# A change to a kernel

A Trainium2 kernel in raw Bass. Each change is traced through the code before it is run; then its result is given, and at the end why.

## The inputs

From the reference program:

~~~python
D_MODEL = 1024
BATCH = 1
SEQ = 256
DEPTH = 2
HEAD_DIM = 64
HG_HEADS = 4
HG_WIDTH = HG_HEADS * HEAD_DIM
HG_CHUNK = 64
ATT_HEADS = 8
ATT_KV_HEADS = 2
ATT_WIDTH = ATT_HEADS * HEAD_DIM
ATT_KV_WIDTH = ATT_KV_HEADS * HEAD_DIM
WINDOW = 128
ROPE_THETA = 10000.0
SG_GROUPS = 4
SG_WIDTH = SG_GROUPS * HEAD_DIM
SG_CHUNK = 128
MIX_WIDTH = HG_WIDTH + ATT_WIDTH + SG_WIDTH
IN_SPLITS = (HG_WIDTH, HG_WIDTH, HG_WIDTH, HG_WIDTH,
             ATT_WIDTH, ATT_KV_WIDTH, ATT_KV_WIDTH,
             SG_WIDTH, SG_WIDTH)
IN_WIDTH = sum(IN_SPLITS)
D_FF = 2816
PLE_DIM = 256
N_NORMS = 8
EPS = 1e-6
MASK_VALUE = -1e30
LB_FLOOR = 1e-30
N_META = 16
N_A_LAYERS = DEPTH // 2
N_B_LAYERS = DEPTH - N_A_LAYERS
CONV_W = 3
N_HEADS = 8
QK_NOPE_DIM = 128
QK_ROPE_DIM = 64
V_DIM = 128
Q_RANK = 384
KV_RANK = 256
Q_BLOCK = 128
N_GROUPS = 8
EXPERTS_PER_GROUP = 8
N_EXPERTS = N_GROUPS * EXPERTS_PER_GROUP
TOP_K_IN_GROUP = 2
D_EXPERT = 256
EXPERT_BLOCK = 128
NORM_EPS = 1e-6
def setup_inputs(seed=0):
    out = dict(first_inputs(seed))
    for name, value in second_inputs(seed + 1).items():
        if name != "x":
            out[name + "_2"] = value
    return out
def setup_inputs(seed=0):
    import zlib
    import numpy as np
    out = dict(_drawn_inputs(seed))
    spreads = {}
    factors = {'attn_sinks': 4.041,
     'norm_mix_g_2': 3.59,
     'norm_ffn_g_2': 3.805,
     'kv_norm_g_2': 8.0,
     'ckv_norm_g_2': 8.0,
     'cq_norm_g_2': 8.0,
     'final_norm_g_2': 2.827}
    for name, (base, spread) in spreads.items():
        noise = np.random.default_rng([zlib.crc32(name.encode()), seed]).standard_normal(out[name].shape)
        drawn = base * np.exp(spread * noise) if base else spread * noise
        out[name] = __import__('jax').numpy.asarray(drawn.astype(out[name].dtype))
    for name, factor in factors.items():
        out[name] = (out[name] * factor).astype(out[name].dtype)
    return out
~~~

## The kernel

This version passes the check below. Parts that the changes do not touch are left out, as marked.

~~~python
from contextlib import ExitStack
import numpy as np
import concourse.bass as bass
from concourse import mybir
F32 = mybir.dt.float32
I32 = mybir.dt.int32
ALU = mybir.AluOpType
ACT = mybir.ActivationFunctionType
AX = mybir.AxisListType
P = 128
D = 1024
KD = D // P
# ... lines 13 to 18 left out
UNIT = 6144
PART = UNIT // 3
D_FF = 2816
FF_UNITS = D_FF // 256
FT = D_FF // P
HD = 64
LN_FLOOR = float(np.log(np.float32(1e-30)))
NG = 8
NE = 64
BLK = 32
TOPK = 2
GROUP = SLOTS
MAX_BLOCKS = NE + (T2 * TOPK) // BLK
MAX_GROUPS = -(-MAX_BLOCKS // GROUP)
DE = 256
Q_RANK = 384
KV_RANK = 256
ROPE2 = 64
NH2 = 8
TWO_PI = 2.0 * np.pi
C1 = 6.28125
C2 = float(np.float32(TWO_PI - C1))
C3 = float(np.float32(TWO_PI - C1 - np.float64(np.float32(C2))))
ROUND = 1.5 * 2.0 ** 23
LEVELS = [64, 32, 16, 8, 4, 2, 1, 0]
def const_table():
    p = np.arange(P)[:, None].astype(np.float64)
    c = np.arange(P)[None, :].astype(np.float64)
    parts, at, n = [], {}, 0
    def put(name, a):
        nonlocal n
        a = np.ascontiguousarray(np.broadcast_to(a, (P, a.shape[1]))).astype(np.float32)
        at[name] = (n, a.shape[1])
        parts.append(a)
        n += a.shape[1]
    put("ident", (p == c))
    put("ones", np.ones((P, P)))
    put("minus_half", np.full((P, 8), -0.5))
    put("before", (p < c))
    neg = -1e30
    put("upto", (p <= c))
    put("window", np.concatenate([np.where(c > p, 0, neg), np.where(c <= p, 0, neg)], 1))
    key = np.arange(T2)[None, :]
    first, parts, first_n, n = parts, [], n, 0
    put("causal0", np.where(key <= META + p, 0, neg))
    put("causal1", np.where(key <= META + P + p, 0, neg))
    put("causal2", np.where(key[:, :META] <= p, 0, neg))
    put("iota", np.broadcast_to(c, (P, P)))
    put("block_starts", np.broadcast_to(BLK * (1 + np.arange(8))[None], (P, 8)))
    put("valid", np.concatenate([np.ones((P, 2)), (p < META)], 1))
    put("fold", (p % 32 == c[:, :META]))
    second, parts, second_n, n = parts, first, n, first_n
    inv = np.float32(10000.0) ** (-np.arange(32, dtype=np.float32) / np.float32(32))
    put("inv_freq", inv[None])
    put("spare", np.zeros((P, 96)))
    masks = []
    for s in LEVELS:
        if s:
            node = (p // (2 * s)) == (c // (2 * s))
            masks.append(node & (p % (2 * s) < s) & (c % (2 * s) >= s))
        else:
            masks.append(p == c)
    put("levels", np.concatenate(masks, 1))
    return np.concatenate(parts, 1), np.concatenate(second, 1), at
CONSTS, CONSTS2, CONST_AT = const_table()
NCONST = CONSTS.shape[1]
NCONST2 = CONSTS2.shape[1]
CONST_FIRST = 2 * P + 8
SECOND = ("causal0", "causal1", "causal2", "iota", "block_starts", "valid", "fold")
ROWS2 = ["norm_mix_g_2", "norm_ffn_g_2", "kv_norm_g_2", "ckv_norm_g_2", "cq_norm_g_2", "conv_w_2",
         "hgrn_lb_logits"]
def expert_parts(gate, up, down):
# ... lines 91 to 97 stand in the diff
    return np.ascontiguousarray(np.concatenate([w[:, 0:256], heads, w[:, 768:1024]], 1))
def by_partition(w, k):
    return np.ascontiguousarray(w.reshape(k, P, -1).transpose(1, 0, 2).reshape(P, -1))
def mla_parts(dkv, dq, ukv, uq):
    rope = dkv[:, KV_RANK:]
    down = np.concatenate([dkv[:, :KV_RANK], rope, rope], 1)
    heads = uq.reshape(Q_RANK, NH2, P + ROPE2)
    up = np.concatenate([x.reshape(Q_RANK, -1) for x in (heads[:, :, :P], heads[:, :, P:])], 1)
    return by_partition(down, KD), by_partition(dq, KD), by_partition(ukv, 2), by_partition(up, 3)
def rope_rows():
    inv = np.float32(10000.0) ** (-np.arange(0, ROPE2, 2, dtype=np.float32) / np.float32(ROPE2))
    ang = (np.arange(T2, dtype=np.float32)[None, :] * inv[np.arange(P) % 32][:, None]).astype(np.float32).astype(np.float64)
    sign = np.where(np.arange(P) % ROPE2 < 32, -1.0, 1.0)[:, None]
    return np.concatenate([np.cos(ang), np.sin(ang) * sign], 1).astype(np.float32)
def row_starts(shapes):
    at, n = {}, 0
    for name in ROWS2:
        at[name] = n
        n += int(np.prod(shapes[name])) // P
    return at, n
ARENA = 16128
LEVELS_AT = CONST_AT["levels"][0]
assert CONST_AT["upto"][0] == LEVELS_AT - 512
class Semaphores:
    def __init__(self, sem):
        self.const_loaded = sem("const_loaded")
        self.small_loaded = sem("small_loaded")
        self.h_loaded = sem("h_loaded")
        self.gl_ready = sem("gl_ready")
        self.h_half = sem("h_half")
        self.h_turned = sem("h_turned")
        self.xT_act = sem("xT_act")
        self.xT_vec = sem("xT_vec")
        self.h_sq = sem("h_sq")
        self.diag_ready = sem("diag_ready")
        self.r_done = sem("r_done")
        self.y_done = sem("y_done")
        self.y_sq = sem("y_sq")
        self.rows_loaded = sem("rows_loaded")
        self.pad = sem("pad")
        self.h_upd = sem("h_upd")
        self.ms_ready = sem("ms_ready")
        self.rstd_ready = sem("rstd_ready")
        self.square_done = sem("square_done")
        self.xn_ready = sem("xn_ready")
        self.xn_turned = sem("xn_turned")
        self.xT_ready = sem("xT_ready")
        self.router_loaded = sem("router_loaded")
        self.pe_step = sem("pe_step")
        self.vec_step = sem("vec_step")
        self.act_step = sem("act_step")
        self.routed = sem("routed")
        self.sums_ready = sem("sums_ready")
        self.first_ahead_loaded = sem("first_ahead_loaded")
        self.second_ahead_loaded = sem("second_ahead_loaded")
        self.rows_ready = sem("rows_ready")
        self.prod_done = sem("prod_done")
        self.prod_taken = sem("prod_taken")
        self.p1_copied = sem("p1_copied")
        self.silu_ready = sem("silu_ready")
        self.hidden_ready = sem("hidden_ready")
        self.hid_turned = sem("hid_turned")
        self.hidT_ready = sem("hidT_ready")
        self.down_ready = sem("down_ready")
        self.down_done = sem("down_done")
        self.y_parts = sem("y_parts")
        self.y_made = sem("y_made")
        self.tail_taken = sem("tail_taken")
        self.qf_done = sem("qf_done")
        self.z_done = sem("z_done")
# ... lines 168 to 242 left out
def build(nc, A, out):
    ctx = ExitStack()
    with ctx:
# ... lines 246 to 252 left out
        h = sb("h", [P, 3, D])
        xn = sb("xn", [P, 3, D])
# ... lines 255 to 260 left out
        rows = sb("rows", [P, 4, D])
# ... lines 262 to 299 left out
        def take(at, shape):
# ... lines 301 to 305 left out
            elif len(shape) == 3:
                v = v.rearrange("p (a b c) -> p a b c", a=shape[0], b=shape[1])
            elif len(shape) == 4:
# ... lines 309 to 341 left out
        sgm = take(0, [2, D])
# ... lines 343 to 346 left out
        def first_tables(pool):
# ... lines 348 to 363 left out
            for k, dst, quarter in ((k1, rope_sin, 0.0), (k2, rope_cos, np.pi / 2)):
# ... lines 365 to 372 left out
                if k is k1:
# ... lines 374 to 405 left out
        def part_of(u0, q):
            return ring[:, (u0 + q // 3) % SLOTS, PART * (q % 3):PART * (q % 3 + 1)]
        def counted(use, slot):
            return 48 * use + (16, 32, 48, 48)[slot]
        def part_arrived(engine, l, u0, q):
# ... lines 411 to 414 left out
            elif use == slot == 0 and q == 1:
                engine.wait_ge(S.first_ahead_loaded, 16)
            elif use == 0 and q == 3 and slot == 1:
# ... lines 418 to 427 left out
        def cols(name, n, first=0):
            return gT2[:, G2[name] + first:G2[name] + first + n]
        def several(name, n):
            return [[ctx.enter_context(nc.semaphore(f"moe{i}_{name}{j}")) for j in range(n)] for i in range(DEPTH)]
        slot_free = [ctx.enter_context(nc.semaphore(f"slot_free{j}")) for j in range(SLOTS)]
        gu_loaded, gu_used = several("gu_loaded", 2), several("gu_used", 2)
        HALF = KD // 2
        LAST_BANK = (6, 0, 2)
        M = [MoeSemaphores(lambda name: ctx.enter_context(nc.semaphore(f"moe{i}_{name}"))) for i in range(DEPTH)]
        cb = take(0, [2, 2, T2])
        zp = take(1088, [2, T2 + 2])
        cy = take(1636, [2, T2])
        convT = take(2180, [KD, T2])
        rb3, rb3sq = arena[:, 4400:4400 + T2], arena[:, 4672:4672 + T2]
        diag3 = take(4944, [3, P])
        strips = take(5328, [2, 512])
        conv_out_a = take(6352, [10, 512])
        conv_out_b = rowsf[:, 1024:4096].rearrange("p (k n) -> p k n", k=6)
        def conv_out(n, k):
            if n == 0:
                return conv_out_a[:, k, :]
            return conv_out_a[:, 8 + k, :] if k < 2 else conv_out_b[:, k - 2, :]
        wr = take(15552, [KD, NG + NE])
        gk = small[:, 32:40]
        earlier = arena[:, 1092:1100]
        r8 = [take(800 + 24 * i, [3, 8]) for i in range(10)]
        r1 = [arena[:, 1044 + 4 * i:1047 + 4 * i] for i in range(12)]
        e1, e2 = [take(1100 + 192 * i, [3, NE]) for i in range(2)]
        e12 = take(1100, [2, 3, NE])
        tab = take(1868, [2, 3, NE])
        rank6, slot6, over6, extra6 = [arena[:, 3280 + 6 * i:3286 + 6 * i].rearrange("p (a t) -> p a t", a=2) for i in range(4)]
        thr = take(2252, [NE, 8])
        nextra, xend, xstart, first_slot, extra_slot = [arena[:, 2764 + 64 * i:2828 + 64 * i] for i in range(5)]
        dg = arena[:, 8800:8864]
        endcol = arena[:, 3148:3149]
        cmpe = arena[:, 3152:3184]
        eid = arena[:, 3184:3280].bitcast(I32)
        ng = arena[:, 3150:3151].bitcast(I32)
        ng_last = arena[:, 3151:3152].bitcast(I32)
        pos = arena[:, 3304:3310]
        cmpk = arena[:, 3140:3148]
        ngf = arena[:, 3149:3150]
        oh1, onehot = take(3312, [3, P]), take(3696, [3, P])
        xgT = take(4400, [KD, P])
        sl = arena[:, 4080:4336]
        hid2 = arena[:, 11456:11712]
        hidT = take(5936, [2, P])
        ysb = arena[:, 6704:7728]
        weightsT = arena[:, 7728:7728 + T2]
        weights_, weights1 = take(8000, [3, P]), take(8400, [3, P])
        wgt = {i: arena[:, 8864 + 4 * i:8867 + 4 * i] for i in range(2)}
        def chunks_of(v):
            return [v[:, 512 * q:512 * q + 512] for q in range(v.shape[1] // 512)]
        ringf = ring[:, :, :].rearrange("p s w -> p (s w)")
        def ring_parts(n, j0, j1):
            return ringf[:, (GROUP * n + j0) * PART:(GROUP * n + j1) * PART]
        class Place:
            def __init__(self, *pieces):
                self.pieces = pieces
                self.chunks = [c for v in pieces for c in chunks_of(v)]
                assert len(self.chunks) == PART // 512
            def first(self, x):
                return 512 * sum(len(chunks_of(v)) for v in self.pieces[:x])
        RING = [[Place(ring_parts(n, j, j + 1)) for j in range(GROUP)] for n in range(3)]
        WHOLE = [Place(arena[:, 11712:11712 + PART]), Place(rowsf[:, 1024:1024 + PART]), Place(arena[:, 8896:8896 + PART]),
                 Place(xT[:, :, :].rearrange("p k t -> p (k t)")[:, 0:PART])]
        BITS = [Place(const[:, LEVELS_AT:LEVELS_AT + 1024], sgw[:, :, :].rearrange("p g t -> p (g t)"), arena[:, 10944:11456]),
                Place(mixed_rows[:, 0:1024], const[:, LEVELS_AT - 512:LEVELS_AT], rowsf[:, 3072:3584]),
                Place(rowsf[:, 3584:4096], arena[:, 0:512], arena[:, 5424:5936], arena[:, 6192:6704]),
                Place(arena[:, 13760:15296], arena[:, 15552:16064])]
        META_ROWS = Place(h[:, 2, :], xn[:, 2, :])
        ROUTING = Place(arena[:, 576:576 + PART])
        ALONE = [[ROUTING], [META_ROWS, ROUTING]]
        WRITTEN = (7, 3)
# ... lines 502 to 511 stand in the diff
                return ALONE[i][j]
            return quad(i, g, n)[j]
        def signal_of(i, g, n):
            if g == 1:
                return (S.first_ahead_loaded, S.second_ahead_loaded, unit_loaded[0])[n]
            if g % 2 == 0 and 0 < g < WRITTEN[i]:
                return unit_loaded[n + 1]
            return (gu_loaded[i][0], gu_loaded[i][1], M[i].dn_loaded)[n]
        def loads_of(i, g, n):
            if g == 0:
                return 2
            if (g, n) == (1, 2):
                return 1 + sum(len(v.pieces) for v in ALONE[i])
            v = quad(i, g, n)
            return 1 if v in RING else sum(len(u.pieces) for u in v)
        def landed_tables():
            at = {id(unit_loaded[x]): counted(16, x) for x in range(SLOTS)}
            at.update({id(S.first_ahead_loaded): 16, id(S.second_ahead_loaded): 16})
            table = {}
            for i in range(DEPTH):
                for g in range(WRITTEN[i]):
                    for n in range(3):
                        sem = id(signal_of(i, g, n))
                        at[sem] = at.get(sem, 0) + 16 * loads_of(i, g, n)
                        table[i, g, n] = at[sem]
            ahead = [[at[id((gu_loaded[i][0], gu_loaded[i][1], M[i].dn_loaded)[n])] + 16 * (1 - WRITTEN[i]) for n in range(3)]
                     for i in range(DEPTH)]
            return table, ahead
        LANDED, SURPLUS = landed_tables()
        rope_rows_ = take(0, [2, T2])
        rsb, ksb, qsb = [arena[:, 544 + T2 * i:544 + T2 * (i + 1)] for i in range(3)]
        latsq = take(1360, [5, T2])
        ropetmp = take(2720, [2, 2, T2])
        ckvT = take(3808, [2, T2])
        cqT = take(4352, [3, T2])
        krT = arena[:, 5296:5296 + T2]
        qrT = take(5568, [NH2 // 2, T2])
        val = take(6656, [3, NH2 * P])
        diagm = take(9728, [3, P])
        knT, qnT = xT2, xT
        prob = [take(at, [2, T2]) for at in (10064, 10608, 11152, 0)]
        probT = [take(at, [2, 3, P]) for at in (544, 1312, 2720, 3488)]
        eps_ms = small[:, 192:195]
        STEPS = [(t, p) for t in range(2) for p in range(4)]
        NS = len(STEPS)
        Q = slice(META, T2)
        PROBS0, OUT0, PAIR0 = 2 * DEPTH, 2 * DEPTH, 3 * DEPTH
        def bank_set(s):
            return 2 * (s % 2 if s < 4 else (s - 2) % 3)
        def keys(t):
            return {0: (META + P, [0, 2]), 1: (T2, [0, 1, 2])}[t]
        def parts_of(i, n, e, count):
            return A["expert_parts"][i, n][:, bass.ds(e, count), :].rearrange("p e w -> p (e w)")
        def ring_load(sp, i, g, n, j0=0, j1=GROUP):
            loaded = signal_of(i, g, n)
            place = RING.index(quad(i, g, n))
            return sp.dma_start(ring_parts(place, j0, j1), parts_of(i, n, g * GROUP + j0, j1 - j0)).then_inc(loaded, 16)
        def place_load(sp, i, g, n, j, xs=None):
            place = home(i, g, n, j)
            src, loaded = parts_of(i, n, g * GROUP + j, 1), signal_of(i, g, n)
            for x in range(len(place.pieces)) if xs is None else xs:
                at, v = place.first(x), place.pieces[x]
                sp.dma_start(v, src[:, at:at + v.shape[1]]).then_inc(loaded, 16)
        def mla_weights(sp, groups):
            def load(n, dst, src, pieces):
                w = src.shape[1] // pieces
                for i in range(pieces):
                    sp.dma_start(dst[:, w * i:w * (i + 1)], src[:, w * i:w * (i + 1)]).then_inc(S_mla[n], 16)
            for half in range(2):
                sp.wait_ge(gu_used[0][half], groups * GROUP)
            load(0, ringf[:, 8192:8192 + 3072], A["mla_dkv"], 2)
# ... lines 583 to 586 left out
            load(3, ring_parts(2, 3, 4)[:, 0:1536], A["mla_uq"][:, 3072:4608], 1)
# ... lines 588 to 619 left out
        def mla_pe(pe):
# ... lines 621 to 628 left out
            uq = [ringf[:, 4096:5632], ringf[:, 5632:7168], ring_parts(2, 3, 4)[:, 0:1536]]
# ... lines 630 to 675 left out
            def q_rope(pair):
                if pair >= 2:
                    pe.wait_ge(S.mla_roped, pair - 1)
                for k in range(3):
                    last = mm(PS[:, 6 + pair % 2, Q], lhsT=uq[k][:, D + pair * P:D + (pair + 1) * P], rhs=cqT[:, k, Q],
# ... lines 681 to 692 left out
            def scores(s):
# ... lines 694 to 699 left out
                elif s == 4:
                    pe.wait_ge(S.mla_copied, MLA_ITEMS)
                elif s > 4:
# ... lines 703 to 946 left out
        def second_weights(sp, load):
            bcu = A["conv_w_in_2"][0].rearrange("(k p) f -> p k f", p=P)
            for i in range(4):
                v = ring[:, i, :].rearrange("p (s k f) -> p s k f", s=3, k=KD)
                load(16, i, [(v[:, s], bcu[:, :, s * D + 256 * i:s * D + 256 * (i + 1)]) for s in range(3)])
            w = A["conv_w_out_2"][0].rearrange("(k p) f -> p k f", p=P)
            sp.wait_ge(S.h_upd, 9)
            for a, b in ((0, 3), (3, 6), (6, 8)):
                sp.dma_start(conv_out_a[:, a:b], w[:, a:b, 0:512]).then_inc(S.final_loaded, 16)
            sp.dma_start(conv_out_a[:, 8:10], w[:, 0:2, 512:1024]).then_inc(S.final_loaded, 16)
            for a, b in ((2, 5), (5, 8)):
                sp.dma_start(conv_out_b[:, a - 2:b - 2], w[:, a:b, 512:1024]).then_inc(S.final_loaded, 16)
            groups = experts(sp, 0)
            mla_weights(sp, groups)
            experts(sp, 1)
        def experts(sp, i):
            if i == 0:
                place_load(sp, 0, 1, 0, 0)
                place_load(sp, 0, 1, 1, 3, (0,))
                place_load(sp, 0, 1, 1, 0, (0, 1))
                place_load(sp, 0, 1, 1, 1, (0, 1))
                sp.wait_ge(slot_free[0], 1)
                ring_load(sp, 0, 0, 0, 0, 3)
                sp.wait_ge(slot_free[1], 1)
                ring_load(sp, 0, 0, 0, 3, 4)
                ring_load(sp, 0, 0, 1, 0, 2)
                sp.wait_ge(slot_free[2], 1)
                ring_load(sp, 0, 0, 1, 2, 4)
                ring_load(sp, 0, 0, 2, 0, 1)
                sp.wait_ge(slot_free[3], 1)
                ring_load(sp, 0, 0, 2, 1, 4)
                sp.wait_ge(S.pe_step, 1)
                place_load(sp, 0, 1, 0, 1)
                place_load(sp, 0, 1, 0, 2)
                place_load(sp, 0, 1, 1, 0, (2,))
                place_load(sp, 0, 1, 1, 1, (2,))
                place_load(sp, 0, 1, 1, 2)
            else:
                sp.wait_ge(slot_free[2], 2)
                ring_load(sp, 1, 0, 0, 0, 2)
                sp.wait_ge(slot_free[3], 2)
                ring_load(sp, 1, 0, 0, 2, 4)
                ring_load(sp, 1, 0, 2, 3, 4)
                sp.wait_ge(S.mla_scores, NS)
                place_load(sp, 1, 1, 0, 1)
                place_load(sp, 1, 1, 1, 1, (2,))
                place_load(sp, 1, 1, 1, 2, (2,))
                sp.wait_ge(S.mla_probs_turned, NS)
                place_load(sp, 1, 1, 1, 2, (1,))
                place_load(sp, 1, 1, 1, 0, (2,))
                sp.wait_ge(S.mla_pv, NS)
                place_load(sp, 1, 1, 1, 2, (3,))
                place_load(sp, 1, 1, 0, 2)
                sp.wait_ge(slot_free[0], 2)
                ring_load(sp, 1, 0, 1, 0, 2)
                sp.wait_ge(slot_free[1], 2)
                ring_load(sp, 1, 0, 1, 2, 4)
                sp.wait_ge(S.pe_step, 5)
            place_load(sp, i, 1, 1, 3, (1,))
            place_load(sp, i, 1, 0, 3)
            def part_used(g, n):
                if n < 2:
                    sp.wait_ge(gu_used[i][n], GROUP * (g + 1))
                else:
                    sp.wait_ge(M[i].dn_used, 2 * GROUP * (g + 1))
            for q in range(5, 3 * WRITTEN[i] + 3):
                g, n = q // 3, q % 3
                before = max(p for p in range(q) if quad(i, p // 3, p % 3) is quad(i, g, n))
                part_used(before // 3, before % 3)
                if q == 5:
# ... lines 1017 to 1023 stand in the diff
                    ring_load(sp, i, g, n)
            with sp.Fori(WRITTEN[i] + 1, STATIC) as g:
                for n, loaded in enumerate((gu_loaded[i][0], gu_loaded[i][1], M[i].dn_loaded)):
                    if n < 2:
                        sp.wait_ge(gu_used[i][n], g * GROUP)
                    else:
                        sp.wait_ge(M[i].dn_used, g * 2 * GROUP)
                    sp.dma_start(ring_parts(n, 0, GROUP), parts_of(i, n, g * GROUP, GROUP)).then_inc(loaded, 16)
            sp.wait_ge(S.routed, i + 1)
            groups = sp.value_load(ng[0:1, 0:1], min_val=NE // GROUP, max_val=MAX_GROUPS)
            final = sp.value_load(ng_last[0:1, 0:1], min_val=NE // GROUP - 1, max_val=MAX_GROUPS - 1)
            def fetched(g, in_halves):
                es = [sp.value_load(eid[0:1, bass.ds(g * GROUP + j, 1)], min_val=0, max_val=NE - 1) for j in range(GROUP)]
                for half in range(2):
                    sp.wait_ge(gu_used[i][half], g * GROUP)
                    for j in range(GROUP):
                        sp.dma_start(ring_parts(half, j, j + 1), parts_of(i, half, es[j], 1)).then_inc(gu_loaded[i][half], 16)
                sp.wait_ge(M[i].dn_used, g * 2 * GROUP)
                if not in_halves:
                    for j in range(GROUP):
                        sp.dma_start(ring_parts(2, j, j + 1), parts_of(i, 2, es[j], 1)).then_inc(M[i].dn_loaded, 16)
# ... lines 1045 to 1053 stand in the diff
            return groups
        def second_pool(pool, rstd, power):
            for r in range(28, 34):
                rstd(r, 3)
            for t in range(2):
                power(34 + t, rs[:, t:t + 1], ms[:, t:t + 1], 1)
        H2_HALF = {1: 0, 2: 5, 3: 10, 4: 14}
        H2_TURNED = {0: 0, 1: 5, 2: 10, 3: 15}
        H2T_ACT = {0: 0, 1: 3, 2: 6, 3: 10}
        H2T_VEC = {0: 0, 1: 2, 2: 4, 3: 9}
        def h2_copied(b, turned_at, t, n, bank, gain):
            act = nc.scalar
            act.wait_ge(S.h2_turned, H2_TURNED[b] + turned_at)
            for k in range(4):
                last = act.activation(xT[:, 4 * n + k, xcol(t)], PS[:, bank, k * P:(k + 1) * P], ACT.Copy,
                                      scale=gain[:, 4 * n + k:4 * n + k + 1])
            last.then_inc(S.h2T_act, 1)
        def h2_square(b, half_at, t, n):
            act = nc.scalar
            if half_at is not None:
                act.wait_ge(S.h2_half, H2_HALF[b] + half_at)
            pr, c = (META, slice(0, D)) if t == 2 else (P, slice(512 * n, 512 * n + 512))
            return act.activation(xn[0:pr, t, c], h[0:pr, t, c], ACT.Square, scale=1.0 / 32, accum_out=ssq[0:pr, n, t:t + 1])
        def meta_copied(dve, b, turned_at, bank, outs):
            dve.wait_ge(S.h2_turned, H2_TURNED[b] + turned_at)
            for dst, gain in outs:
                last = nc.vector.tensor_tensor(dst[:, :, 0:META], PS[:, bank, 0:KD * META].rearrange("p (k w) -> p k w", w=META),
                                               gain.unsqueeze(2).to_broadcast([P, KD, META]), ALU.mult)
            last.then_inc(S.h2T_vec, 1)
        def last_quarter(dve, b, turned_at, gain):
            dve.wait_ge(S.h2_turned, H2_TURNED[b] + turned_at)
            nc.vector.tensor_tensor(xT[:, 4:8, xcol(1)], PS[:, 3, :].rearrange("p (k w) -> p k w", w=P),
                                    gain[:, 4:8].unsqueeze(2).to_broadcast([P, 4, P]), ALU.mult).then_inc(S.h2T_vec, 1)
        def h2_rstd(dve, b, r, awaited=True):
            dve.wait_ge(S.h2_sq, b + 1)
            nc.vector.scalar_tensor_tensor(ms[:, 0:3], ssq[:, 0, :], EPS, ssq[:, 1, :], ALU.add, ALU.add).then_inc(S.ms_ready, 1)
            if awaited:
                dve.wait_ge(S.rstd_ready, r + 1)
        def h2_turn(b, t, n, bank, half_at):
            pe = nc.tensor
            if b:
                pe.wait_ge(S.h2_half, H2_HALF[b] + half_at)
            if t == 2:
                for k in range(KD):
                    last = pe.transpose(PS[:, bank, k * META:(k + 1) * META], h[0:META, 2, k * P:(k + 1) * P], ident[0:META, 0:META])
            else:
                for k in range(4):
                    last = pe.transpose(PS[:, bank, k * P:(k + 1) * P], h[:, t, (4 * n + k) * P:(4 * n + k + 1) * P], ident)
            last.then_inc(S.h2_turned, 1)
        def meta_strips(src, w):
            for n in range(2):
                for c in range(2):
                    for j in range(4):
                        last = nc.tensor.matmul(PS[32 * j:32 * j + 32, 4 + n, :], lhsT=src[:, 2 * j + c, 0:32], rhs=w(n, 2 * j + c),
                                                start=c == 0, stop=c == 1)
                        if n == c == 1:
                            last.then_inc(S.strips_done, 1)
        def meta_fold(i, bank):
            pe = nc.tensor
            pe.wait_ge(S.const2_loaded, 32)
            pe.wait_ge(S.strips_copied, i + 1)
            for n in range(2):
                last = pe.matmul(PS[0:META, bank + n, :], lhsT=cst("fold"), rhs=strips[:, n, :], start=True, stop=True)
            last.then_inc(S.out_done, 1)
        def conv_projection(pe):
            mm = nc.tensor.matmul
            def products(t, n, ks):
                for k in ks:
                    last = mm(PS[:, 2 * t + n, :], lhsT=convT[:, k, xcol(t)], rhs=conv_out(n, k), start=k == 0, stop=k == KD - 1)
                return last
            for n in range(2):
# ... lines 1125 to 1212 left out
        def moe_act(act, i, r):
# ... lines 1214 to 1245 left out
            with act.Fori(0, WRITTEN[i]) as g:
                group(g)
            if i:
                act.dma_start(rows[:, 3, :], A["final_norm_g_2"].unsqueeze(0).to_broadcast([P, D])).then_inc(S.final_loaded, 16)
            with act.Fori(WRITTEN[i], groups) as g:
# ... lines 1251 to 1292 left out
        def moe_vec(dve, i, r):
# ... lines 1294 to 1420 left out
            def gathered(n, only=None):
                for half in range(2) if only is None else (only,):
                    ks = slice(HALF * half, HALF * half + HALF)
                    dve.wait_ge(M[i].selected, 2 * n + half + 2)
                    v_.tensor_tensor(xgT[:, ks], PS[:, half, :].rearrange("p (k w) -> p k w", w=P),
# ... lines 1426 to 1464 left out
            def group(g, is_last):
# ... lines 1466 to 1476 left out
                elif nt == 3:
# ... lines 1478 to 1491 left out
        def second_pe(pe, loaded, dense):
# ... lines 1493 to 1501 left out
            for x in range(KD):
                slot, j, b = x // 2, x % 2, x % 2
                w = ring[:, slot, :].rearrange("p (s k f) -> p s k f", s=3, k=KD)
                if j == 0:
                    loaded(16, slot)
# ... lines 1507 to 1535 left out
        def moe_pe(pe, i):
# ... lines 1537 to 1548 left out
                              start=False, stop=t == nt - 2 and a == 1, skip_group_check=True)
            last.then_inc(S.pe_step, 1)
            for t in range(nt):
                for a in range(2):
                    last = mm(PS[:, 5, 0:NE], lhsT=cst("ones"), rhs=e12[:, a, t, :], start=t == a == 0, stop=t == nt - 1 and a == 1)
            last.then_inc(S.pe_step, 1)
            warm(3)
            def select(n, ks, first=False):
                if ks[0] == 0 and not first:
                    pe.wait_ge(M[i].onehot_ready, nt - 1 + n)
                for k in ks:
                    for t in range(nt):
                        if first and k == 0:
                            pe.wait_ge(M[i].onehot_ready, t + 1)
                        w = META if t == 2 else P
                        bank, at = (7 * (k // 2), k % 2) if first else (k // HALF, k % HALF)
                        last = mm(PS[:, bank, at * P:(at + 1) * P], lhsT=xn[0:w, t, k * P:(k + 1) * P],
                                  rhs=onehot[0:w, t, :], start=t == 0, stop=t == nt - 1)
                    if k % HALF == HALF - 1 or first and k == 1:
                        last.then_inc(M[i].selected, 1)
            LOW, HIGH = range(HALF), range(HALF, KD)
            pe.wait_ge(S.xn2_ready, i + 1)
            select(1, LOW, True)
            def combine(n, t, bank=6, adds=None):
                w = META if t == 2 else P
                if bank == 6:
                    pe.wait_ge(M[i].added, nt * n + (t if adds is None else adds) + 1)
                for c in range(2):
                    if t == 0:
                        pe.wait_ge(M[i].y_copied, 2 * n + c + 1)
                    last = mm(PS[0:w, bank + c, :], lhsT=weightsT[:, P * t:P * t + w], rhs=ysb[:, c * 512:(c + 1) * 512],
                              start=True, stop=True)
                last.then_inc(M[i].combined, 1)
            def hidden_turn(g):
                pe.wait_ge(M[i].hidden, g + 2)
                for f in range(2):
                    last = nc.tensor.transpose(PS[:, 3, f * P:(f + 1) * P], hid2[:, f * P:(f + 1) * P], ident)
                pe.wait_ge(M[i].weights_ready, g + 1)
                for t in range(nt):
                    w = META if t == 2 else P
                    last = nc.tensor.transpose(PS[:, 4, P * t:P * t + w], weights_[0:w, t, :], ident[0:w, 0:w])
                last.then_inc(M[i].hid_turned, 1)
            def arrived(g, n, static, listed):
                if static is not None:
                    pe.wait_ge(signal_of(i, static, n), LANDED[i, static, n])
                    return
                loaded = (gu_loaded[i][0], gu_loaded[i][1], M[i].dn_loaded)[n]
                if listed:
                    pe.wait_ge(loaded, g * 64)
                else:
                    pe.wait_ge(loaded, g * 16 + max(SURPLUS[i][n], 0))
            def gate_up(g, half, static=None, listed=False):
                pe.wait_ge(M[i].xgT_ready, 1 if static == half == 0 else 2 * g + half + 2)
                arrived(g, half, static, listed)
                for k in (LOW, HIGH)[half]:
                    if static == 0 and k == HALF // 2:
                        pe.wait_ge(M[i].xgT_ready, 2)
                    for j in range(GROUP):
                        w = (RING[half][j] if static is None else home(i, static, half, j)).chunks
                        last = mm(PS[BLK * j:BLK * (j + 1), 2, :], lhsT=xgT[:, k, j * BLK:(j + 1) * BLK],
                                  rhs=w[k % HALF], start=k == 0, stop=k == KD - 1)
                        if k % HALF == HALF - 1:
                            last.then_inc(gu_used[i][half], 1)
            def down(g, static=None, ns=range(2), is_last=False, listed=False):
                if ns[0] == 0:
                    pe.wait_ge(M[i].hidT_ready, g + 1)
                    arrived(g, 2, static, listed)
                for n in ns:
                    if is_last and n:
                        pe.wait_ge(S_mla[3], 16 * HALVES_LOADS[i])
                    for f in range(2):
# ... lines 1620 to 1626 stand in the diff
                gate_up(0, 0, 0)
                select(1, HIGH[:1])
                pe.wait_ge(S.vec_step, 4 * i + 4)
                mm(PS[:, 7, 0:32], lhsT=cst("ones")[0:NE, :], rhs=cmpe[0:NE, :], start=True, stop=True).then_inc(S.pe_step, 1)
                select(1, HIGH[1:])
                gate_up(0, 1, 0)
                select(2, LOW)
                hidden_turn(0)
                select(2, HIGH[:1])
                down(0, 0)
                select(2, HIGH[1:])
            def rest(g, static=None, listed=False):
                combine(g, 0)
                combine(g, 1, 0)
                if nt == 3:
                    combine(g, 2, 6, 1)
                hidden_turn(g)
                pe.wait_ge(M[i].added, nt * g + 3)
                select(g + 2, LOW[:1])
                down(g, static, listed=listed)
                select(g + 2, LOW[1:])
                select(g + 2, HIGH)
            def written_out(g):
                gate_up(g, 0, g)
                gate_up(g, 1, g)
                rest(g, g)
            def group(g, listed):
                gate_up(g, 0, listed=listed)
                gate_up(g, 1, listed=listed)
                rest(g, listed=listed)
            def last_group(g):
                gate_up(g, 0, listed=True)
                combine(g, 0)
                pe.wait_ge(M[i].xgT_ready, 2 * g + 3)
                combine(g, 1, 0)
                gate_up(g, 1, listed=True)
                if nt == 3:
                    combine(g, 2, 6, 1)
                hidden_turn(g)
                def weighted(c, tiles):
                    for t in tiles:
                        w = META if t == 2 else P
                        mm(PS[0:w, LAST_BANK[t] + c, :], lhsT=weightsT[:, P * t:P * t + w], rhs=ysb[:, c * 512:(c + 1) * 512],
                           start=True, stop=True).then_inc(M[i].combined, 1)
                down(g, ns=(0,), is_last=True, listed=True)
                pe.wait_ge(M[i].added, nt * g + nt + 1)
                pe.wait_ge(M[i].y_copied, 2 * g + 3)
                weighted(0, range(nt - 1))
                down(g, ns=(1,), is_last=True, listed=True)
                weighted(0, (nt - 1,))
                pe.wait_ge(M[i].y_copied, 2 * g + 4)
                weighted(1, range(nt))
            pe.sem_inc(M[i].combined, nt)
            first_group()
            for g in range(1, WRITTEN[i]):
                written_out(g)
            for n in range(3):
                if SURPLUS[i][n] < 0:
                    pe.sem_inc((gu_loaded[i][0], gu_loaded[i][1], M[i].dn_loaded)[n], -SURPLUS[i][n])
            with pe.Fori(WRITTEN[i], STATIC) as g:
                group(g, False)
            for n in range(3):
                pe.sem_inc((gu_loaded[i][0], gu_loaded[i][1], M[i].dn_loaded)[n], (64 - 16) * (STATIC - 1) - max(SURPLUS[i][n], 0))
            pe.wait_ge(S.routed, i + 1)
            groups = pe.value_load(ng[0:1, 0:1], min_val=NE // GROUP, max_val=MAX_GROUPS)
            final = pe.value_load(ng_last[0:1, 0:1], min_val=NE // GROUP - 1, max_val=MAX_GROUPS - 1)
            with pe.Fori(STATIC, final) as g:
                group(g, True)
            last_group(final)
        @block.sync
        def _(sp):
# ... lines 1698 to 1731 left out
            for l in range(DEPTH):
# ... lines 1733 to 1744 left out
                load(USES * l + U_PLE // SLOTS, s, [
                    (ring[:, s, 0:D], proj[:, 0, :]), (ring[:, s, D:2 * D], proj[:, 1, :]),
                    (ring[:, s, 2 * D:2 * D + 512].rearrange("p (t d) -> p t d", t=2),
# ... lines 1748 to 1758 left out
        def _(pool):
# ... lines 1760 to 1767 left out
            for l in range(DEPTH):
# ... lines 1769 to 1772 left out
                for i in range(4):
                    nc_.dma_start(rows[:, i, :], A["norm_gains"][bass.ds(l, 1), 2 * i + 1, :].to_broadcast([P, D])).then_inc(S.rows_loaded, 16)
# ... lines 1775 to 1992 left out
        def _(dve):
            v_ = nc.vector
            settle = dve.drain
            def rstd(r, n, width, sums=None, sq=None):
                dve.wait_ge(S.square_done, (r - POWS * DEPTH + 2 * DEPTH if sq is None else sq) + 1)
                if sums is not None:
# ... lines 1999 to 2002 left out
            def post(l, i, n0, factor, src, made=None):
                b = 4 * l + i
                def half(v, u):
                    return v[:, u // 2, 512 * (u % 2):512 * (u % 2) + 512]
                def gained(u):
                    if made is None:
# ... lines 2009 to 2012 left out
                    v_.scalar_tensor_tensor(half(xn, u), src(u), factor, rows[:, i, 512 * (u % 2):512 * (u % 2) + 512],
# ... lines 2014 to 2018 left out
                def updated(t):
                    settle()
                    dve.wait_ge(S.rstd_ready, POWS * l + n0 + t + 1)
                    for u in (2 * t, 2 * t + 1):
                        v_.scalar_tensor_tensor(half(h, u), half(xn, u), rsy[:, t:t + 1], half(h, u),
# ... lines 2024 to 2029 left out
                if made is None:
# ... lines 2031 to 2142 left out
            def ffn_post(l, i, n0, m):
                b = 4 * l + i
                def half(v, u):
                    return v[:, u // 2, 512 * (u % 2):512 * (u % 2) + 512]
                def gained(u):
                    v_.scalar_tensor_tensor(tail_gained[u], half(xn, u), 0.5, rows[:, i, 512 * (u % 2):512 * (u % 2) + 512],
# ... lines 2149 to 2153 left out
                def updated(t):
                    settle()
                    dve.wait_ge(S.rstd_ready, POWS * l + n0 + t + 1)
                    for u in (2 * t, 2 * t + 1):
                        v_.scalar_tensor_tensor(half(h, u), tail_gained[u], rsy[:, t:t + 1], half(h, u),
# ... lines 2159 to 2162 left out
                v_.tensor_tensor(half(xn, 0), PS[:, 0, :], tail_p1, ALU.add).then_inc(S.y_made, 1)
# ... lines 2164 to 2170 left out
                v_.tensor_tensor(half(xn, 1), PS[:, 1, :], tail_u4, ALU.add).then_inc(S.y_made, 1)
# ... lines 2172 to 2179 left out
                v_.tensor_tensor(half(xn, 3), PS[:, 2, :], tail_u3, ALU.add).then_inc(S.y_made, 1)
                dve.wait_ge(S.y_parts, 6 * m + 6)
                v_.tensor_tensor(half(xn, 2), PS[:, 6, :], tail_u3, ALU.add).then_inc(S.y_made, 1)
# ... lines 2183 to 2356 left out
            def ple(l):
# ... lines 2358 to 2360 left out
                def half(u):
                    return sgm[:, u // 2, 512 * (u % 2):512 * (u % 2) + 512]
                def made(u):
                    dve.wait_ge(S.gate_ready, 4 * l + u + 1)
                    v_.tensor_tensor(half(u), half(u), PS[:, 4 + u, :], ALU.mult).then_inc(S.ple_ready, 1)
                post(l, 3, 12, 1.0, half, made)
# ... lines 2367 to 2400 left out
        def _(pe):
# ... lines 2402 to 2420 left out
            def loaded(use, slot):
                pe.wait_ge(unit_loaded[slot], counted(use, slot))
            def ffn(l, m, u0, q):
# ... lines 2424 to 2426 left out
                def product(out, a, b, slot=None):
                    for k in range(4):
                        last = mm(out, lhsT=a[:, k, :], rhs=b[:, 256 * k:256 * (k + 1)], start=k == 0, stop=k == 3)
                        if k == 0 and slot is not None:
# ... lines 2431 to 2441 left out
                def unit(u):
# ... lines 2443 to 2447 left out
                    done = emptied(2 * u - 2) if emptied(2 * u - 2) is not None else emptied(2 * u - 1)
# ... lines 2449 to 2524 left out
                for d in range(1, FF_UNITS - 2):
# ... lines 2526 to 2528 left out
                    if done is not None and d - 1 not in KEPT:
# ... lines 2530 to 2551 left out
                for d in KEPT:
                    last = down(d, 7)
                    done = emptied(2 * FF_UNITS + d)
                    if done is not None:
# ... lines 2556 to 2566 left out
            def first_values(l, q, n):
                u = U_IN + 1
                if n == 0:
                    loaded(USES * l + u // SLOTS, u % SLOTS)
# ... lines 2571 to 2576 left out
            def mixer(l):
                QF, AKV, AQ, HH, SU = range(U_IN, U_IN + 5)
                def arrived(u):
                    loaded(USES * l + u // SLOTS, u % SLOTS)
# ... lines 2581 to 2762 left out
            def p_turn(l):
                slot = U_PLE % SLOTS
                loaded(USES * l + U_PLE // SLOTS, slot)
                pv = ring[:, slot, 2 * D:2 * D + 512].rearrange("p (t d) -> p t d", t=2)
# ... lines 2767 to 2770 left out
            def project(l, t):
# ... lines 2772 to 2774 left out
                w = slot_w(slot, 2, D)
# ... lines 2776 to 2782 left out
            def ple(l):
                for i in range(2):
                    u = U_PLE + 1 + i
                    loaded(USES * l + u // SLOTS, u % SLOTS)
# ... lines 2787 to 2817 left out
            second_pe(pe, loaded, dense)
def kernel(**inputs):
# ... lines 2820 to 2832 left out
    out = nc.dram_tensor("out", (1, SEQ, D), F32, kind="ExternalOutput").ap()
# ... lines 2834 to 2836 left out
~~~

## The check

Each version is built for the chip and then run in the instruction-level simulator with its race detector on. The run must end, and the outputs must be finite and agree with the reference within bounds. A version can fail by a data race, a semaphore race, a deadlock, NaN or inf, wrong values, a read of memory that it has not written, or a refusal by the build. The simulator fills memory that was never written with NaN and refuses most reads of bytes that still belong to an earlier tile. The race detector takes semaphore waits and drains, with what follows from them, as order. Queue order serves between TensorE's matmuls and transposes, except in the row-tile case below; on another engine it does not order a compute instruction's write after an earlier compute instruction's read, whatever the distance. It also counts as data races, when nothing orders them, two engines on one PSUM bank and 32-partition quadrant, reads included; two matmuls from different row tiles of one tiling mode into one bank and quadrant; and two Pool instructions in which different Q7 cores both read or both write the same 16 partitions, the cores being counted from each operand's start partition. A wait on an engine's compute instruction covers its earlier compute instructions. Most reads of SBUF or PSUM bytes last written under another tensor's name are refused, padding included.

## Change 1, to the kernel above

~~~diff
--- before.py
+++ after.py
@@ -91,7 +91,7 @@
     layers, experts = gate.shape[:2]
     gu = np.stack([w.reshape(layers, experts, P, 2, 4, 256) for w in (gate, up)], 5)
     gu = gu.transpose(0, 1, 3, 2, 4, 5, 6).reshape(layers, experts, 2, P, PART)
-    dn = down.reshape(layers, experts, 2, P, D).transpose(0, 1, 3, 2, 4).reshape(layers, experts, 1, P, PART)
+    dn = down.reshape(layers, experts, 2, P, 2, 512).transpose(0, 1, 3, 4, 2, 5).reshape(layers, experts, 1, P, PART)
     return np.ascontiguousarray(np.concatenate([gu, dn], 2).transpose(0, 2, 3, 1, 4))
 def w_out_rows(w):
     heads = w[:, 256:768].reshape(DEPTH, 2, 4, HD, D).transpose(0, 2, 1, 3, 4).reshape(DEPTH, 512, D)
@@ -502,10 +502,12 @@
         STATIC = NE // GROUP - 2
         def quad(i, g, n):
             q = 3 * g + n
-            if g >= WRITTEN[i] or q < 3:
+            if g >= (6, 3)[i] or q < 3:
                 return RING[n]
             if q < 5:
                 return (WHOLE, BITS)[q - 3]
+            if i == 0 and q >= 9:
+                return BITS if q == 9 else (RING + [WHOLE])[(q - 10) % 4]
             return (RING + [WHOLE])[(q - 5) % 4]
         def home(i, g, n, j):
             if (g, n) == (1, 2) and j < len(ALONE[i]):
@@ -1017,7 +1019,7 @@
                     ring_load(sp, i, 1, 2, len(ALONE[i]), GROUP)
                     sp.wait_ge(S.routed, i + 1)
                     place_load(sp, i, 1, 2, len(ALONE[i]) - 1)
-                elif quad(i, g, n) is WHOLE:
+                elif quad(i, g, n) not in RING:
                     for j in range(GROUP):
                         place_load(sp, i, g, n, j)
                 else:
@@ -1045,9 +1047,8 @@
                     return
                 for n, loaded in ((0, M[i].dn_loaded), (1, S_mla[3])):
                     for j in range(GROUP):
-                        to = ring_parts(2, j, j + 1).rearrange("p (f n) -> p f n", f=2)
-                        from_ = parts_of(i, 2, es[j], 1).rearrange("p (f n) -> p f n", f=2)
-                        sp.dma_start(to[:, :, 512 * n:512 * n + 512], from_[:, :, 512 * n:512 * n + 512]).then_inc(loaded, 16)
+                        half = parts_of(i, 2, es[j], 1)[:, 1024 * n:1024 * (n + 1)]
+                        sp.dma_start(ring_parts(2, j, j + 1)[:, 1024 * n:1024 * (n + 1)], half).then_inc(loaded, 16)
             with sp.Fori(STATIC, final) as g:
                 fetched(g, False)
             fetched(final, True)
@@ -1620,7 +1621,7 @@
                         for j in range(GROUP):
                             w = (RING[2][j] if static is None else home(i, static, 2, j)).chunks
                             last = mm(PS[BLK * j:BLK * (j + 1), 4 + n, :], lhsT=hidT[:, f, j * BLK:(j + 1) * BLK],
-                                      rhs=w[2 * f + n], start=f == 0, stop=f == 1)
+                                      rhs=w[2 * n + f], start=f == 0, stop=f == 1)
                             if f == 1:
                                 last.then_inc(M[i].dn_used, 1)
             def first_group():
~~~

### Trace

1. The diff, in order.
 - `expert_parts`: the down weights go from (p, f, n·512) to `transpose(0, 1, 3, 4, 2, 5)`, a host layout.
 - `quad`: new places for i = 0 from q = 9 on. BITS is used a second time and g = 6 goes to RING. `LANDED`, `SURPLUS`, `loads_of` and `home` follow from it.
 - The loader test becomes `not in RING`, so BITS is loaded piece by piece.
 - `fetched` in halves: contiguous 1024-column halves of RING[2], signals `dn_loaded` and `S_mla[3]`.
 - `down`: `w[2 * f + n]` becomes `w[2 * n + f]`, PSUM banks 4 and 5.

2. Layout. `down.reshape(layers, experts, 2, P, 2, 512)` has axes (L, E, f, p, n, c). The transpose gives (L, E, p, n, f, c), and the last three sizes multiply to 2048 = PART. The 512-column chunk number is 2n + f. PE reads `w[2 * n + f]` against `hidT[:, f, ...]` into bank 4 + n. Old chunk 2f + n held the same values, so the products are unchanged. `Place.chunks` lists 512-wide chunks across pieces in order, and `place_load` takes source column `place.first(x)`, so split places keep that numbering.

3. Last group in halves. Half 0 carries columns 0:1024, chunks 0 and 1, which `down(ns=(0,))` reads for f = 0, 1 after `dn_loaded`. Half 1 carries chunks 2 and 3, read when `is_last and n`, after `pe.wait_ge(S_mla[3], 16 * HALVES_LOADS[i])`. Four transfers per semaphore, as before. Had the old column split stayed, half 0 would have lacked chunk 1; the two hunks agree.

4. Places for i = 0: q0-2 RING0,1,2; q3 WHOLE; q4 BITS; q5-8 RING0,1,2,WHOLE; q9 BITS; q10-13 RING0,1,2,WHOLE; q14-17 the same; q18-20 RING0,1,2 by the g ≥ 6 test; q21-23 RING0,1,2. For i = 1 the limit stays 3, so nothing moves.

5. Does each overwrite wait for the right reader? `before` is computed by identity.
 - q9 waits for q4 = (1,1): `gu_used[0][1] >= 8`. Only `gate_up` half 1 adds there, four per group, each on the last k of its j. Value 8 means all of group 1's BITS reads are done.
 - q10 waits for q5 = (1,2): `dn_used >= 16`. Q11 waits for (2,0), q12 for (2,1), q13 for (2,2).
 - q14 waits for (3,1), q15 for (3,2), q16 for (4,0), q17 for (4,1).
 - q18 waits for (4,2), q19 for (5,0), q20 for (5,1). Q21-23 wait for (6,0), (6,1), (6,2).
 The `Fori` from 8 waits `g * GROUP` and `g * 2 * GROUP`, which is group 7's use of the same RING[n]. Every wait names a smaller q, and PE consumes in q order, so no cycle arises.

6. Does (1,2) with `ALONE[0] = [ROUTING]` disturb the RING0 chain? Its j = 0 lies in ROUTING, the other three in RING0. Waiting for all of (1,2) covers both. Closed by `dn_used` 16.

7. Counts. BITS has 3 + 3 + 4 + 2 = 12 pieces; `loads_of(0,3,0)` sums 12, and `place_load` issues 12 increments of 16. The old `is WHOLE` test would have sent BITS into `RING.index`; the new test does not.
 - gu_loaded[0][0]: group 0 gives 32, group 3 gives 192 (224), group 5 gives 16 (240). SURPLUS = 240 − 96 = 144.
 - gu_loaded[0][1]: 32 + 16 + 16 = 64, SURPLUS −32.
 - dn_loaded: 32 + 16 + 64 = 112, SURPLUS 16.

8. Carry to the dynamic loop. At g = 7, n = 0: 240 + 16 = 256 and the wait is 112 + 144 = 256. For n = 1: 64 + 32 (PE's `sem_inc`) + 16 = 112, wait 112. For n = 2: 128, wait 128. At g = 13, n = 0 holds 352; adding 48·13 − 144 = 480 gives 832, and group 14 brings 64, meeting 14·64 = 896. For n = 1: 208 + 624 = 832. For n = 2: 224 + 624 − 16 = 832. All three agree.

9. Can a wait be met by the wrong transfer? The Trainium skill's page on DMA warns that two transfers in flight on one semaphore can fill each other's count. So it is enough that each next load on a semaphore follows PE's wait for the previous one.
 - gu_loaded[0][0]: q15 is issued after (3,2) is used, thus after the wait for 224. Q21 is issued after (6,0), beyond (5,0).
 - gu_loaded[0][1]: q16 after (4,0) used, beyond (3,1); q22 after (6,1).
 - dn_loaded: q17 after (4,1), beyond (3,2); q23 after (6,2).
 - unit_loaded[1]: q12 after (2,1), beyond (2,0); q18 after (4,2). unit_loaded[2]: q13 after (2,2), q19 after (5,0). unit_loaded[3]: q14 after (3,1), q20 after (5,1).
 The 12 BITS transfers share one semaphore, but the wait asks for all of them.
 The PE increment of 32 on gu_loaded[0][1] may coincide with q22's landing. The wait for 112 needs both, and group 8's load needs `gu_used[0][1] >= 32`, after that wait. No other increment can meet it.

10. BITS bytes in use between groups 1 and 3 of layer 0? Arena pieces are 10944:11456, 0:512, 5424:5936, 6192:6704, 13760:15296 and 15552:16064. Neighbours: xgT 4400:5424, hidT 5936:6192, ysb 6704:7728, weights_ from 8000, WHOLE[2] 8896:10944, hid2 11456:11712, WHOLE[0] 11712:13760. None of them overlaps. ROUTING is 576:2624. The routing temporaries lie in 800:4080, but for `dg` at 8800:8864 and `wgt` from 8864.

11. Later owners of BITS include `wr` at 15552 for layer 1, `rope_rows_` at 0:544, `rows[:, 3, :]`. The printed `rows` load runs only `if i`. `mla_weights` first waits `gu_used[0][half] >= groups * GROUP`, past group 3, so whatever SP loads there follows the second BITS use. The lines issuing the layer 1 loads of `wr` and the rotary rows are left out; if another queue issued them right after group 1 they would collide with q9. Nothing printed does so.

12. Earlier contents: `const` from LEVELS_AT − 512, `sgw` and `mixed_rows` were already overwritten by the q4 load, so no reader from before expects them at q9. PE's `fold`, `ones` and `ident` are outside the levels range or used earlier: `ident` and `ones` open the table, and `fold` was put in the second one.

13. WHOLE now serves q8, q13, q17 instead of q8, q12, q16, q20. Its last use ends earlier, so any later writer of its bytes in xT or rows has more slack than before, given the unchanged waits on group totals.

14. Operands. Each piece of a `place_load` and each half in `fetched` is a 128-partition SBUF range of 512 to 2048 columns. Matmul rhs stays 512 fp32 columns, one PSUM bank, and the row and column positions are untouched.

15. Weighing. Layout, landing counts, surplus and reuse waits all agree in printed lines. The riskiest access is the q9 load into BITS, closed towards PE by `gu_used[0][1] >= 8`; the remaining doubt is a left-out early load for layer 1. The forecast is a pass.

Verdict before the run: it passes the check (chance of passing: 79 in 100).

### Result

The version passed the check. It also gave the right result on a Trainium2 chip.

## Why change 1 passed

A near version failed with a semaphore race:

~~~text
SemaphoreRace: PE (I-9840) waits for semaphore $222 moe0_gu_loaded0 >= 240, which can be met by SP (I-400) (incremented it to 240) and also by SP (I-409) (incremented it to 256): on hardware the wait may pass after either.
~~~

From that version to this one:

~~~diff
--- before.py
+++ after.py
@@ -499,9 +499,9 @@
         ROUTING = Place(arena[:, 576:576 + PART])
         ALONE = [[ROUTING], [META_ROWS, ROUTING]]
-        WRITTEN = (6, 3)
+        WRITTEN = (7, 3)
         STATIC = NE // GROUP - 2
         def quad(i, g, n):
             q = 3 * g + n
-            if g >= WRITTEN[i] or q < 3:
+            if g >= (6, 3)[i] or q < 3:
                 return RING[n]
             if q < 5:
~~~

The tightest place is the reuse of a loading semaphore when the ring order changes. For layer 0, `quad` makes q14 = (4,2), q15 = (5,0), q18 = (6,0) and q21 = (7,0) relevant. RING[0] holds q14, q18 and q21. The load of q18 waits only for q14's readers, `dn_used` >= 40, and PE reaches that before its wait for (5,0).

With `WRITTEN = (7, 3)`, `signal_of` sends (6,0) to `unit_loaded[1]`, by `g % 2 == 0 and 0 < g < WRITTEN[i]`. The next increment of `gu_loaded[0][0]` after 240 is then q21's. It waits for `gu_used[0][0] >= 28`, which lies past PE's wait for 240.

With 6, `quad` is unchanged, but (6,0) falls back to `gu_loaded[0][0]`. Its increment, 240 to 256, can come before PE has passed the wait for (5,0), and nothing orders it after the increment to 240. That matches the message: wait >= 240, met by 240 and by 256. By the code, (6,1) and (6,2) would have the same fault on their semaphores; the message names only the first.

The rule for a `>=` wait that counts loads: an increment that the wait does not count must be ordered after the wait or after the increments that the wait counts. The Trainium skill's page on DMA gives the chip hazard of two transfers in flight sharing one semaphore.

The trace in hindsight. The deciding step is 9: it has each later load on a semaphore follow PE's wait for the earlier one, which is enough, and lists q15, q18 and q21 with the right predecessors. Recounted, `gu_loaded[0][0]` goes 32, 224, 240, 256. `SURPLUS` is 144, -32 and 16, and all three semaphores reach 832 before group 14. Step 15 ranks the BITS bytes as riskiest, while the near run shows that the margin in step 9 was the fragile one. Step 11 rested on left-out lines about layer 1 loads; the simulator pass shows no such race there, and the chip run gave the right result.

To carry over. When a change alters which buffer a load reuses, recheck, for each completion semaphore, that the next load incrementing it is ordered after the consumer's wait for the previous value or after the increments which that wait counts, since the buffer's reuse wait may name an earlier reader.
